# A change to a kernel

A Trainium2 kernel in Tile for eight cores. Each change is traced through the code before it is run; then its result is given, and at the end why.

## The inputs

From the reference program:

~~~python
D_MODEL = 1024
BATCH = 1
SEQ = 512
DEPTH = 1
CTX_LEN = 256
GRID_W = 64
N_ATTN_HEADS = 16
QK_NOPE_DIM = 64
QK_ROPE_DIM = 32
V_HEAD_DIM = 64
Q_LORA_RANK = 384
KV_LORA_RANK = 256
ROPE_THETA = 10000.0
Q_BLOCK = 128
ATTN_SCALE = (QK_NOPE_DIM + QK_ROPE_DIM) ** -0.5
N_SSD_HEADS = 16
SSD_HEAD_DIM = 64
SSD_GROUPS = 2
HEADS_PER_GROUP = N_SSD_HEADS // SSD_GROUPS
SSD_STATE = 128
SSD_CONV = 5
SSD_CHUNK = 128
D_INNER = N_SSD_HEADS * SSD_HEAD_DIM
GN = SSD_GROUPS * SSD_STATE
XBC_WIDTH = D_INNER + 2 * GN
ATTN_WIDTH = N_ATTN_HEADS * V_HEAD_DIM
MIX_WIDTH = ATTN_WIDTH + D_INNER
D_FF = 2816
FFN_CONV = 3
N_MOD = 6
EPS = 1e-6
IN_SPLITS = (Q_LORA_RANK, KV_LORA_RANK, QK_ROPE_DIM, D_INNER, XBC_WIDTH, 2 * N_SSD_HEADS)
IN_WIDTH = sum(IN_SPLITS)
IN_OFFSETS = tuple(int(o) for o in np.cumsum(IN_SPLITS)[:-1])
kernel_name = "hybrid_mla_ssd_diffusion_layer"
~~~

## The kernel

This version passes the check below. Parts that the changes do not touch are left out, as marked.

~~~python
from contextlib import ExitStack
import ml_dtypes
import numpy as np
import concourse.bass as bass
from concourse import mybir
BF = mybir.dt.bfloat16
F32 = mybir.dt.float32
AF = mybir.ActivationFunctionType
ALU = mybir.AluOpType
AXX = mybir.AxisListType.X
GROUPS = [list(range(8))]
AX = ("core_a", "core_b", "hbm")
EPS = 1e-6
ATTN_SCALE = 96 ** -0.5
# ... lines 15 to 26 left out
C_I, C_TRF, C_TRB, C_SLF, C_SLB, C_MNF, C_MNB, C_NI, C_PAIR, C_NTF, C_NTB = [128 * i for i in range(11)]
# ... lines 28 to 63 left out
def kernel(tc, ins, outs):
    nc = tc.nc
    out = outs[0]
    V, S, P, T, SP = nc.vector, nc.scalar, nc.gpsimd, nc.tensor, nc.sync
    es = ExitStack()
    with es:
# ... lines 70 to 74 left out
        def tl(name, shape, dt=BF):
            if name in SHARE:
                return cur[0].tile(shape, dt, name=name, tag=SHARE[name])
            return (sb if name in PERM else cur[0]).tile(shape, dt, name=name)
        def pt1(name, dt=F32):
            return ps1.tile([128, 512] if dt == F32 else [128, 1024], dt, name=name, tag="p1")
        def pt2(name, dt=F32):
            return ps2.tile([128, 1024] if dt == F32 else [128, 2048], dt, name=name, tag="p2")
# ... lines 83 to 86 left out
        hM = tl("hM", [128, 8, 512])
        hC = tl("hC", [128, 8, 256])
        wA = tl("wA", [128, 8, 128])
        wB = tl("wB", [128, 8, 128])
        wX = tl("wX", [128, 8, 128])
        wZ = tl("wZ", [128, 8, 128])
        preBC = tl("preBC", [128, 776])
        preX = tl("preX", [128, 776])
        dgX = tl("dgX", [128, 5, 128])
        dgB = tl("dgB", [128, 5, 32])
# ... lines 97 to 100 left out
        krt = tl("krt", [128, 2, 512])
        dtS = tl("dtS", [128, 768], F32)
        m01g = tl("m01g", [128, 8, 32], F32)
        m01s = tl("m01s", [128, 32], F32)
        wm1 = tl("wm1", [128, 4096])
        xts = [tl(f"xt{i}", [128, 3, 1024]) for i in range(2)]
        def xt(t):
# ... lines 108 to 114 stand in the diff
        SP.dma_start(out=xt(0), in_=ins["x"][0, 0:128, :])
# ... lines 116 to 125 stand in the diff
            SP.dma_start(out=xt(t), in_=ins["ctx"][0, 128 * t - 512:128 * t - 384, :])
        pid = SP.partition_id()
        wi = ins["w_in"][0].rearrange("(k p) c -> p k c", p=128)
        SP.dma_start(out=wA[:, :, 64:96], in_=wi[:, :, 640:672])
        SP.dma_start(out=wA[:, :, 0:32], in_=wi[:, :, bass.ds(pid * 32 + 384, 32)])
        SP.dma_start(out=wA[:, :, 32:64], in_=wi[:, :, bass.ds(pid * 32 + 2720, 32)])
# ... lines 132 to 149 stand in the diff
        rtab = nc.inline_tensor(_rope_pack(), name="rtab")
        SP.dma_start(out=rope[:], in_=rtab[:, :])
        for g in range(2):
            SP.dma_start(out=wZ[:, :, 64 * g:64 * g + 64], in_=wi[:, :, bass.ds(pid * 64 + 672 + 512 * g, 64)])
        wkv_raw = tl("wkv_raw", [128, 2, 256])
        wkvv = ins["w_kv_up"][0].rearrange("(r j p) c -> r j p c", r=8, j=2)
        for j in range(2):
            SP.dma_start(out=wkv_raw[:, j, :], in_=wkvv[:, j, :, bass.ds(pid * 256, 256)])
# ... lines 158 to 161 left out
        SP.dma_start(out=cst[:, 128:C_N], in_=ctab[:, 128:C_N])
        woS = tl("woS", [128, 8, 1024])
        woA = tl("woA", [128, 8, 1024])
        wu = tl("wu", [128, 8, 704])
        ident = cst[:, C_I:C_I + 128]
        ones = tl("ones", [128, 512])
        eps = tl("eps", [128, 1], F32)
        one1 = tl("one1", [128, 1], F32)
        gpad = tl("gpad", [128, 3, 514])
        vx = tl("vx", [128, 6, 2, 128])
        kT = [tl(f"kT{h}", [97, 768]) for h in range(2)]
        qT = [tl(f"qT{h}", [97, 512]) for h in range(2)]
        V.memset(ones[:], 1.0)
        V.memset(eps[:], EPS)
        V.memset(one1[:], 1.0)
        def warm(n, w=512):
            pdum = pt1("pdum")
# ... lines 179 to 191 stand in the diff
        V.tensor_tensor(cs[:], ce[:], cT[:], op=ALU.mult)
# ... lines 193 to 269 stand in the diff
        V.tensor_tensor(m01[:], m01[:], bm[:, 0:16].unsqueeze(2).to_broadcast([128, 16, 2]), op=ALU.add)
        V.scalar_tensor_tensor(out=sc[:], in0=m01[:, 8:16, :], scalar=1.0, in1=n_mixpre.unsqueeze(2).to_broadcast([128, 8, 2]),
                               op0=ALU.add, op1=ALU.mult)
        def modul(eng, o, i, k, e):
            if eng is S:
# ... lines 275 to 309 stand in the diff
        pcBC = pt1("pcBC")
        for k in range(5):
            T.matmul(pcBC[32:64, :], lhsT=dgB[32:64, k, :], rhs=preBC[32:64, k:k + 512], start=(k == 0), stop=(k == 4))
            T.matmul(pcBC[96:128, :], lhsT=dgB[96:128, k, :], rhs=preBC[96:128, k:k + 512], start=(k == 0), stop=(k == 4))
        for k in range(5):
            T.matmul(pcBC[64:96, 0:256], lhsT=dgB[32:64, k, :], rhs=preBC[32:64, 516 + k:772 + k], start=(k == 0), stop=(k == 4))
        for k in range(8):
            T.matmul(pX[:, 512:768], lhsT=wX[:, k, :], rhs=hC[:, k, :], start=(k == 0), stop=(k == 7))
        S.activation(out=dtS[96:128, :], in_=pA[96:128, 0:768], func=AF.Copy)
        S.activation(out=sB[32:64, 0:512], in_=pcBC[32:64, :], func=AF.Silu, bias=cwB[32:64, 5:6])
        S.activation(out=sC[96:128, :], in_=pcBC[96:128, :], func=AF.Silu, bias=cwB[96:128, 5:6])
        S.activation(out=sB[32:64, 512:768], in_=pcBC[64:96, 0:256], func=AF.Silu, bias=cwB[64:96, 5:6])
# ... lines 322 to 326 left out
        for k in range(8):
            T.matmul(pZ[:], lhsT=wZ[:, k, :], rhs=hM[:, k, :], start=(k == 0), stop=(k == 7))
        TOK = [512, 640, 0, 128, 256, 384]
        pd = pt1("pd")
        for c in range(6):
            T.matmul(pd[:, 4 * c:4 * c + 4], lhsT=dtS[96:128, TOK[c]:TOK[c] + 128], rhs=sel[96:128, :], start=True, stop=True)
        pxc = pt2("pxc")
        OFF = [516, 644, 0, 128, 256, 384]
        for c in range(6):
# ... lines 336 to 342 stand in the diff
        S.activation(out=xs[:].rearrange("p c d -> p (c d)"), in_=pxc[:, 0:768], func=AF.Silu)
        S.preload_act_table_set(SET_LNEXP)
        ckvG = tl("ckvG", [128, 2, 768])
        cqG = tl("cqG", [128, 3, 512])
        BG = tl("BG", [128, 2, 768])
        CG = tl("CG", [128, 2, 512])
# ... lines 349 to 351 left out
        na = tl("na", [128, 6, 4], F32)
        dt = tl("dt", [128, 6, 4], F32)
        aB = tl("aB", [128, 6, 4])
        eA = tl("eA", [128, 4], F32)
# ... lines 356 to 361 left out
        dI = tl("dI", [128, 2, 128])
        block2 = tc.collective(replica_groups=GROUPS, shared_outs=[ckvG[:], cqG[:], BG[:], CG[:], m25g[:]], sems=5)
        cc = block2.__enter__()
        for n, (dst, src, j) in enumerate(((cqG, cqS[:], 3), (ckvG, ckvS[:], 2), (BG, sB[32:64, :], 2), (CG, sC[96:128, :], 2))):
            inc = cc.remote_dma_broadcast_einops(dst[:], src, remote_sem=cc.sems[n], repeat="R (j p) f -> S (R p) j f", sizes={"j": j})
            cc.wait_inc(cc.sems[n], inc, acquire=[dst[:]])
        P.tensor_tensor(kT[0][64:96, 0:512], krt[64:96, 0, :], krt[64:96, 1, :], op=ALU.add)
# ... lines 369 to 382 stand in the diff
        wkv = tl("wkv", [128, 2, 2, 128])
# ... lines 384 to 407 stand in the diff
        S.activation(out=rk[:], in_=rk32[:], func=AF.Exp, scale=-0.5)
        pdc = pt1("pdc")
        aF, aBk = aB[:, :, 0:2], aB[:, :, 2:4]
        T.matmul(pdc[:, 0:12], lhsT=cst[:, C_SLF:C_SLF + 128], rhs=aF, start=True, stop=True)
        T.matmul(pdc[:, 12:24], lhsT=cst[:, C_SLB:C_SLB + 128], rhs=aBk, start=True, stop=True)
# ... lines 413 to 448 stand in the diff
            for j in range(3):
                T.matmul(pq[:], lhsT=wq[:, j, h, :], rhs=cqG[:, j, :], start=(j == 0), stop=(j == 2))
# ... lines 451 to 492 stand in the diff
                T.matmul(pmr[96:97, 128 * qt:128 * qt + 128], lhsT=mx[:, h, qt:qt + 1], rhs=cst[:, C_NI:C_NI + 128], start=True, stop=True)
            S.activation(out=qT[h][96:97, :], in_=pmr[96:97, :], func=AF.Copy)
        queries(0)
        pv = pt2("pv")
        for c in range(6):
# ... lines 498 to 523 stand in the diff
        fcw = tl("fcw", [128, 3, 3])
        fcb = tl("fcb", [128, 3])
        fw = ins["ffn_conv_w"][0].rearrange("k c -> c k")
        fb = ins["ffn_conv_b"][0].rearrange("(c o) -> c o", o=1)
        with nc.allow_non_contiguous_dma(reason="small"):
# ... lines 529 to 534 stand in the diff
        CL = ([0, 1, 2, 3, 4], [1, 0, 5, 4, 3])
        pS5 = pt1("pS5")
        pS = []
        for d in range(2):
            pSd = pt1("pSd")
            pS.append([pSd[:, 128 * n:128 * n + 128] for n in range(4)] + [pS5[:, 128 * d:128 * d + 128]])
            for n, c in enumerate(CL[d]):
                for j in range(2):
                    for g in range(2):
                        T.matmul(pS[d][n][64 * g:64 * g + 64, 64 * j:64 * j + 64],
                                 lhsT=BTk[:, c, j, 64 * g:64 * g + 64], rhs=xdd[d][:, c, g, :], start=True, stop=True)
        def chain(d):
            V.tensor_copy(h0[d][:], pS[d][0])
            prev = h0[d][:]
            for n in range(1, 5):
                nxt = H[d][:, (n - 1 if d == 0 else 4 - n), :]
# ... lines 551 to 603 stand in the diff
            cs_ = slice(128 * c, 128 * c + 128)
            seq = []
            for g in range(2):
                gs = slice(64 * g, 64 * g + 64)
                seq.append([(xs[:, 2 + c, gs], dI[:, g, :])]
                           + [(xd[d][:, c, g, :], W[d][g][:, cs_]) for d in range(2)]
                           + [(Hb[d][gs, c, j, :], CE[d][gs, j, cs_]) for d in range(2) for j in range(2)])
# ... lines 611 to 618 left out
        ssdG = tl("ssdG", [128, 8, 64])
        atG = tl("atG", [128, 8, 64])
        with tc.collective(replica_groups=GROUPS, shared_outs=[ssdG[:], atG[:]], sems=2) as cc:
            for n, (dst, src) in enumerate(((ssdG, ssdS), (atG, atS))):
                inc = cc.remote_dma_broadcast_einops(dst[:], src[:].rearrange("p (s t) -> p s t", s=8), remote_sem=cc.sems[n],
                                                     rearrange="R p S t -> S p R t")
                cc.wait_inc(cc.sems[n], inc, acquire=[dst[:]])
# ... lines 626 to 632 left out
        V.scalar_tensor_tensor(out=s1[:], in0=m25[:, 16:24], scalar=1.0, in1=n_ffnpre, op0=ALU.add, op1=ALU.mult)
# ... lines 634 to 645 left out
        for i in range(3):
            n = SZ[i]
            P.tensor_tensor(dgF[0:n, i, :, 0:n], ident[0:n, 0:n].unsqueeze(1).to_broadcast([n, 3, n]),
                            fcw[0:n, i, :].unsqueeze(2).to_broadcast([n, 3, n]), op=ALU.mult)
        eph.close()
        cur[0] = es.enter_context(tc.sbuf_pool(name="late", bufs=1, reuse_waits="tile"))
        wd = [tl(f"wd{i}", [128, 8, 1024]) for i in range(3)]
        wdv = ins["w_down"][0].rearrange("(r q) c -> q r c", r=8)
        for i in range(3):
            for h in range(2):
                P.dma_start(out=wd[i][0:SZ[i], 4 * h:4 * h + 4, :],
                             in_=wdv[128 * i:128 * i + SZ[i], 4 * h:4 * h + 4, :])
# ... lines 658 to 664 stand in the diff
                T.matmul(pssd[64 * h:64 * h + 64, 0:1], lhsT=sqs[:, r, :], rhs=ones[:, 0:1], start=(r == 0), stop=(r == 7))
        S.activation(out=st[:, 3:4], in_=pssd[:, 0:1], func=AF.Ln, scale=1.0 / 1024, bias=eps[:])
        S.activation(out=st[:, 4:5], in_=st[:, 3:4], func=AF.Exp, scale=-0.5)
        pmS = pt1("pmS")
        for r in range(8):
            for h in range(2):
                T.matmul(pmS[64 * h:64 * h + 64, :], lhsT=ssdW[:, r, :], rhs=woS[:, r, 512 * h:512 * h + 512], start=(r == 0), stop=(r == 7))
        mS = tl("mS", [128, 512], F32)
        V.tensor_scalar(out=mS[:], in0=pmS[:], scalar1=st[:, 4:5], scalar2=None, op0=ALU.mult)
# ... lines 674 to 690 left out
        V.scalar_tensor_tensor(out=x2[:], in0=mxg[:], scalar=r1, in1=xr[:], op0=ALU.mult, op1=ALU.add)
        r2 = rms_col(x2[:], 8)
        x2n = tl("x2n", [128, 512])
        V.tensor_scalar(out=x2n[:], in0=x2[:], scalar1=r2, scalar2=None, op0=ALU.mult)
# ... lines 695 to 705 left out
        with tc.collective(replica_groups=GROUPS, shared_outs=[h2G[:]], sems=1) as cc:
            inc = cc.remote_dma_broadcast_einops(h2G[:], h2s[:].rearrange("p j h t -> p (j h t)"), remote_sem=cc.sems[0], repeat="R p f -> S p R f")
            cc.wait_inc(cc.sems[0], inc, acquire=[h2G[:]])
# ... lines 709 to 722 left out
        with tc.collective(replica_groups=GROUPS, shared_outs=[a[:] for a in acG], sems=3) as cc:
            for i in range(3):
# ... lines 725 to 732 left out
                inc = cc.remote_dma_broadcast_einops(acG[i][0:n], act[0:n, i, :].rearrange("p (s t) -> p s t", s=8),
                                                     remote_sem=cc.sems[i], rearrange="R p S t -> S p R t")
                cc.wait_inc(cc.sems[i], inc, acquire=[acG[i][0:n]])
# ... lines 736 to 747 left out
        V.scalar_tensor_tensor(out=yb[:], in0=yo[:], scalar=r3, in1=x2[:], op0=ALU.mult, op1=ALU.add)
        oG = tl("oG", [128, 8, 512])
        with tc.collective(replica_groups=GROUPS, shared_outs=[oG[:]], sems=1) as cc:
            inc = cc.remote_dma_broadcast_einops(oG[:], yb[:], remote_sem=cc.sems[0], repeat="R p f -> S p R f")
            cc.wait_inc(cc.sems[0], inc, acquire=[oG[:]])
        for h, eng in ((0, SP), (1, S)):
            eng.dma_start(out=out[0].rearrange("(r t) c -> t r c", t=64)[:, :, 512 * h:512 * h + 512], in_=oG[64 * h:64 * h + 64, :, :])
~~~

## The check

Each version is built for the chip and then run in the instruction-level simulator with its race detector on. The run must end, and the outputs must be finite and agree with the reference within bounds. A version can fail by a data race, a semaphore race, a deadlock, NaN or inf, wrong values, a read of memory that it has not written, or a refusal by the build. The simulator fills memory that was never written with NaN and refuses most reads of bytes that still belong to an earlier tile. Tile gives a tile its slot at its first write; tiles of one tag take their slots in the order in which the code first writes them, while other ready work may be reordered; a deadlock over slots is found when the kernel is built.

## Change 1, to the kernel above

~~~diff
--- before.py
+++ after.py
@@ -108,7 +108,7 @@
             return xts[t // 3][:, t % 3, :]
         cT = tl("cT", [128, 2])
         cst = tl("cst", [128, C_N])
-        va_rows = tl("va_rows", [80, 128])
+        va_rows = tl("va_rows", [93, 128])
         ctab = nc.inline_tensor(_const_pack(), name="ctab")
         SP.dma_start(out=cT[:, 0:1], in_=ins["c"].rearrange("o k -> k o"))
         SP.dma_start(out=cT[:, 1:2], in_=ins["c_ctx"].rearrange("(k o) -> k o", o=1))
@@ -116,10 +116,6 @@
         SP.dma_start(out=wm0[:], in_=ins["w_mod"][0, :, 0:2048])
         SP.dma_start(out=cst[:, 0:128], in_=ctab[:, 0:128])
         SP.dma_start(out=xt(1), in_=ins["x"][0, 128:256, :])
-        va_src = [ins["b_mod"][0].rearrange("(a b) -> a b", b=128)]
-        va_src += [ins[k][0].rearrange("(a b) -> a b", b=128) for k in ("mix_pre_norm", "ffn_pre_norm", "mix_post_norm", "ffn_post_norm")]
-        for n, (a, b) in enumerate(((0, 48), (48, 56), (56, 64), (64, 72), (72, 80))):
-            S.dma_start(out=va_rows[a:b, :], in_=va_src[n])
         for t in (2, 3):
             SP.dma_start(out=xt(t), in_=ins["x"][0, 128 * t:128 * t + 128, :])
         for t in (4, 5):
@@ -132,18 +128,6 @@
         SP.dma_start(out=wA[:, :, 96:128], in_=wi[:, :, 3232:3264])
         SP.dma_start(out=wB[:, :, 0:48], in_=wi[:, :, bass.ds(pid * 48, 48)])
         SP.dma_start(out=wB[:, :, 96:128], in_=wi[:, :, bass.ds(pid * 32 + 2976, 32)])
-        cwB = tl("cwB", [128, 6])
-        cwX = tl("cwX", [128, 5])
-        xbrow = tl("xbrow", [1, 128])
-        scw = ins["ssd_conv_w"][0].rearrange("k c -> c k")
-        scb = ins["ssd_conv_b"][0].rearrange("(c o) -> c o", o=1)
-        scbr = ins["ssd_conv_b"]
-        with nc.allow_non_contiguous_dma(reason="small"):
-            SP.dma_start(out=cwB[32:64, 0:5], in_=scw[bass.ds(pid * 32 + 1024, 32), :])
-            SP.dma_start(out=cwB[32:64, 5:6], in_=scb[bass.ds(pid * 32 + 1024, 32), :])
-            SP.dma_start(out=cwB[64:96, 5:6], in_=scb[bass.ds(pid * 32 + 1024, 32), :])
-            SP.dma_start(out=cwB[96:128, 0:5], in_=scw[bass.ds(pid * 32 + 1280, 32), :])
-            SP.dma_start(out=cwB[96:128, 5:6], in_=scb[bass.ds(pid * 32 + 1280, 32), :])
         for g in range(2):
             SP.dma_start(out=wX[:, :, 64 * g:64 * g + 64], in_=wi[:, :, bass.ds(pid * 64 + 1696 + 512 * g, 64)])
         rope = tl("rope", [128, 1024])
@@ -179,13 +163,35 @@
             for i in range(n):
                 T.matmul(pdum[:, 0:w], lhsT=ones[:, 0:128], rhs=ones[:, 0:w], start=True, stop=True)
         warm(11)
+        for h in range(2):
+            V.memset(kT[h][96:97, :], 1.0)
+        V.memset(vx[:], 1.0)
+        V.memset(wB[:, :, 48:64], 0.0)
+        for t in (preBC, preX):
+            for a, b in ((0, 2), (514, 518), (774, 776)):
+                V.memset(t[:, a:b], 0.0)
+        V.memset(gpad[:, :, 0:1], 0.0)
+        V.memset(gpad[:, :, 513:514], 0.0)
         junk = tl("junk", [128, 1024])
         junkV = tl("junkV", [128, 1024])
         st = tl("st", [128, 16], F32)
-        rs = tl("rs", [128, 18], F32)
+        rs = tl("rs", [128, 24], F32)
         ce = tl("ce", [128, 2], F32)
         cs = tl("cs", [128, 2])
+        cw5 = tl("cw5", [6, 192])
+        hvr = tl("hvr", [1, 12])
+        sel = tl("sel", [128, 4], F32)
         dg = [tl(f"dg{t}", [128, 128]) for t in range(6)]
+        ppid = P.partition_id()
+        block1 = tc.collective(replica_groups=GROUPS, shared_outs=[m01g[:]], sems=1)
+        cc = block1.__enter__()
+        va_src = [ins["b_mod"][0].rearrange("(a b) -> a b", b=128)]
+        va_src += [ins[k][0].rearrange("(a b) -> a b", b=128) for k in ("mix_pre_norm", "ffn_pre_norm", "mix_post_norm", "ffn_post_norm")]
+        for n, (a, b) in enumerate(((0, 48), (48, 56), (56, 64), (64, 72), (72, 80))):
+            P.dma_start(out=va_rows[a:b, :], in_=va_src[n])
+        P.dma_start(out=va_rows[80:83, :].rearrange("j (r p) -> j r p", r=8), in_=ins["q_norm"][0].rearrange("(r j p) -> j r p", r=8, j=3))
+        P.dma_start(out=va_rows[83:85, :].rearrange("j (r p) -> j r p", r=8), in_=ins["kv_norm"][0].rearrange("(r j p) -> j r p", r=8, j=2))
+        P.dma_start(out=va_rows[85:93, :].rearrange("r (g p) -> r g p", g=2), in_=ins["ssd_norm"][0].rearrange("(g r p) -> r g p", g=2, r=8))
         S.activation(out=ce[:], in_=cT[:], func=AF.Exp, scale=-1.0)
         V.tensor_scalar(out=ce[:], in0=ce[:], scalar1=1.0, scalar2=None, op0=ALU.add)
         V.reciprocal(ce[:], ce[:])
@@ -193,77 +199,67 @@
         pm = pt1("pm")
         for j in range(16):
             T.matmul(pm[:, 2 * j:2 * j + 2], lhsT=wm0[:, 128 * j:128 * j + 128], rhs=cs[:], start=True, stop=True)
-        def sq(t):
-            if t % 2 == 0:
-                S.activation(out=junk[:], in_=xt(t), func=AF.Square, accum_out=rs[:, t:t + 1])
-            else:
-                V.tensor_tensor_reduce(out=junkV[:], in0=xt(t), in1=xt(t), scale=1.0, scalar=0.0, op0=ALU.mult, op1=ALU.add,
-                                       accum_out=rs[:, t:t + 1])
-        sq(0)
+        S.activation(out=junk[:], in_=xt(0), func=AF.Square, accum_out=rs[:, 0:1])
         V.tensor_copy(m01s[:], pm[:, 0:32])
-        with tc.collective(replica_groups=GROUPS, shared_outs=[m01g[:]], sems=1) as cc:
-            inc = cc.remote_dma_broadcast_einops(m01g[:], m01s[:], remote_sem=cc.sems[0], repeat="R p f -> S p R f")
-            cc.wait_inc(cc.sems[0], inc, acquire=[m01g[:]])
-        P.memset(wB[:, :, 48:64], 0.0)
+        inc = cc.remote_dma_broadcast_einops(m01g[:], m01s[:], remote_sem=cc.sems[0], repeat="R p f -> S p R f")
+        cc.wait_inc(cc.sems[0], inc, acquire=[m01g[:]])
+        scw, scb = ins["ssd_conv_w"][0], ins["ssd_conv_b"]
+        for a, w, m, o in ((128, 32, 32, 1024), (160, 32, 32, 1280), (0, 64, 64, 0), (64, 64, 64, 512)):
+            P.dma_start(out=cw5[0:5, a:a + w], in_=scw[:, bass.ds(ppid * m + o, w)])
+            P.dma_start(out=cw5[5:6, a:a + w], in_=scb[0:1, bass.ds(ppid * m + o, w)])
         for t0 in (0, 16):
             P.tensor_scalar(out=wB[:, :, 64 + t0:72 + t0], in0=wA[:, :, 72 + t0:80 + t0], scalar1=-1.0, scalar2=None, op0=ALU.mult)
             P.tensor_copy(wB[:, :, 72 + t0:80 + t0], wA[:, :, 64 + t0:72 + t0])
-        for t in (preBC, preX):
-            for a, b in ((0, 2), (514, 518), (774, 776)):
-                P.memset(t[:, a:b], 0.0)
-        P.memset(gpad[:, :, 0:1], 0.0)
-        P.memset(gpad[:, :, 513:514], 0.0)
-        for q in (32, 96):
-            P.tensor_tensor(dgB[q:q + 32, :, :], ident[q:q + 32, q:q + 32].unsqueeze(1).to_broadcast([32, 5, 32]),
-                            cwB[q:q + 32, 0:5].unsqueeze(2).to_broadcast([32, 5, 32]), op=ALU.mult)
-        ppid = P.partition_id()
-        with nc.allow_non_contiguous_dma(reason="small"):
-            for g in range(2):
-                P.dma_start(out=cwX[64 * g:64 * g + 64, :], in_=scw[bass.ds(ppid * 64 + 512 * g, 64), :])
-                P.dma_start(out=xbrow[0:1, 64 * g:64 * g + 64], in_=scbr[0:1, bass.ds(ppid * 64 + 512 * g, 64)])
-        sel = tl("sel", [128, 4], F32)
+        block1.__exit__(None, None, None)
         seltab = nc.inline_tensor(_sel_pack(), name="seltab")
         P.dma_start(out=sel[96:128, :], in_=seltab[bass.ds(ppid, 1), :, :].rearrange("o a b -> (o a) b"))
-        hv = tl("hv", [128, 3, 4])
         dtb = ins["ssd_dt_bias"][0].rearrange("d (g r) -> r d g", g=2)
         alg = ins["ssd_a_log"][0].rearrange("d (g r) -> r d g", g=2)
         dsk = ins["ssd_d"].rearrange("o (g r) -> r o g", g=2)
         with nc.allow_non_contiguous_dma(reason="small"):
-            P.dma_start(out=hv[:, 0:1, :].rearrange("p o (d g) -> p o d g", g=2), in_=dtb[bass.ds(ppid, 1), :, :].partition_broadcast(128))
-            P.dma_start(out=hv[:, 1:2, :].rearrange("p o (d g) -> p o d g", g=2), in_=alg[bass.ds(ppid, 1), :, :].partition_broadcast(128))
-            P.dma_start(out=hv[:, 2:3, 0:2], in_=dsk[bass.ds(ppid, 1), 0, :].partition_broadcast(128))
-        qnv = tl("qnv", [128, 5])
-        with nc.allow_non_contiguous_dma(reason="small"):
-            for j in range(3):
-                P.dma_start(out=qnv[:, j:j + 1], in_=ins["q_norm"][0].rearrange("(r j p) -> j r p", r=8, j=3)[j].unsqueeze(2))
-            for j in range(2):
-                P.dma_start(out=qnv[:, 3 + j:4 + j], in_=ins["kv_norm"][0].rearrange("(r j p) -> j r p", r=8, j=2)[j].unsqueeze(2))
-        P.tensor_tensor(dgX[:], ident.unsqueeze(1).to_broadcast([128, 5, 128]), cwX[:].unsqueeze(2).to_broadcast([128, 5, 128]), op=ALU.mult)
-        for h in range(2):
-            P.memset(kT[h][96:97, :], 1.0)
-        P.memset(vx[:], 1.0)
-        pva = pt1("pva", BF)
-        T.transpose(pva[:, 0:80], va_rows[:], ident[0:80, 0:80])
-        va = tl("va", [128, 80], F32)
-        bm, n_mixpre, n_ffnpre, n_mixpost, n_ffnpost = (va[:, a:a + n] for a, n in ((0, 48), (48, 8), (56, 8), (64, 8), (72, 8)))
+            P.dma_start(out=hvr[:, 0:4].rearrange("p (o d g) -> p o d g", o=1, g=2), in_=dtb[bass.ds(ppid, 1), :, :].unsqueeze(0))
+            P.dma_start(out=hvr[:, 4:8].rearrange("p (o d g) -> p o d g", o=1, g=2), in_=alg[bass.ds(ppid, 1), :, :].unsqueeze(0))
+            P.dma_start(out=hvr[:, 8:10], in_=dsk[bass.ds(ppid, 1), 0, :])
+        pva = pt1("pva")
+        T.matmul(pva[:, 0:93], lhsT=va_rows[:], rhs=ident[0:93, 0:93], start=True, stop=True)
+        va = tl("va", [128, 93], F32)
+        bm, n_mixpre, n_ffnpre, n_mixpost, n_ffnpost, qnv, snv = (
+            va[:, a:a + n] for a, n in ((0, 48), (48, 8), (56, 8), (64, 8), (72, 8), (80, 5), (85, 8)))
         k01, k23 = pt2("k01"), pt2("k23")
         xk = [k01[:, 0:512], k01[:, 512:1024], k23[:, 0:512], k23[:, 512:1024]] + [pt1(f"xk{k}")[:] for k in range(4, 8)]
         KO = [4, 0, 1, 5, 2, 3, 6, 7]
-        def rstd(t):
-            S.activation(out=rs[:, 6 + t:8 + t], in_=rs[:, t:t + 2], func=AF.Ln, scale=1.0 / 1024, bias=eps[:])
-            S.activation(out=rs[:, 12 + t:14 + t], in_=rs[:, 6 + t:8 + t], func=AF.Exp, scale=-0.5)
-            for e in (t, t + 1):
+        def sq_split(t):
+            S.activation(out=junk[:, 0:512], in_=xt(t)[:, 0:512], func=AF.Square, accum_out=rs[:, 18:19])
+            V.tensor_tensor_reduce(out=junkV[:, 0:512], in0=xt(t)[:, 512:1024], in1=xt(t)[:, 512:1024], scale=1.0, scalar=0.0,
+                                   op0=ALU.mult, op1=ALU.add, accum_out=rs[:, 19:20])
+            V.tensor_tensor(rs[:, t:t + 1], rs[:, 18:19], rs[:, 19:20], op=ALU.add)
+        def rstd(t, n=1):
+            S.activation(out=rs[:, 6 + t:6 + t + n], in_=rs[:, t:t + n], func=AF.Ln, scale=1.0 / 1024, bias=eps[:])
+            S.activation(out=rs[:, 12 + t:12 + t + n], in_=rs[:, 6 + t:6 + t + n], func=AF.Exp, scale=-0.5)
+            for e in range(t, t + n):
                 V.tensor_scalar(out=dg[e][:], in0=ident, scalar1=rs[:, 12 + e:13 + e], scalar2=None, op0=ALU.mult)
-        sq(1)
-        sq(2)
-        for t in (0, 2):
-            if t == 2:
-                sq(3)
-                V.tensor_copy(va[:], pva[:, 0:80])
-            rstd(t)
-            for e in (t, t + 1):
-                for k in KO:
-                    T.matmul(xk[k][:, 128 * e:128 * e + 128], lhsT=xt(e)[:, 128 * k:128 * k + 128], rhs=dg[e][:], start=True, stop=True)
+        def xtr(e):
+            for k in KO:
+                T.matmul(xk[k][:, 128 * e:128 * e + 128], lhsT=xt(e)[:, 128 * k:128 * k + 128], rhs=dg[e][:], start=True, stop=True)
+        def warm_xk(n, a):
+            for i in range(n):
+                T.matmul(xk[7][:, a:512], lhsT=ones[:, 0:128], rhs=ones[:, a:512], start=True, stop=True)
+        warm_xk(3, 0)
+        rstd(0)
+        xtr(0)
+        warm_xk(5, 128)
+        V.tensor_copy(va[:], pva[:, 0:93])
+        sq_split(1)
+        rstd(1)
+        xtr(1)
+        warm_xk(2, 256)
+        sq_split(2)
+        rstd(2)
+        xtr(2)
+        warm_xk(4, 384)
+        sq_split(3)
+        rstd(3)
+        xtr(3)
         m01 = tl("m01", [128, 16, 2], F32)
         sc = tl("sc", [128, 8, 2], F32)
         V.tensor_reduce(m01[:].rearrange("p a b -> p (a b)"), m01g[:].rearrange("p r j -> p j r"), axis=AXX, op=ALU.add)
@@ -275,35 +271,59 @@
                 S.activation(out=o, in_=i, func=AF.Identity, scale=sc[:, k, e:e + 1], bias=m01[:, k, e:e + 1])
             else:
                 V.tensor_scalar(out=o, in0=i, scalar1=sc[:, k, e:e + 1], scalar2=m01[:, k, e:e + 1], op0=ALU.mult, op1=ALU.add)
+        S.activation(out=junk[:], in_=xt(4), func=AF.Square, accum_out=rs[:, 4:5])
         for n, k in enumerate(KO):
-            if n == 4:
-                sq(4)
-                sq(5)
-            modul((S, V)[n % 2], hM[:, k, :], xk[k], k, 0)
-        rstd(4)
+            modul((V, S)[n % 2], hM[:, k, :], xk[k], k, 0)
+            if n == 3:
+                sq_split(5)
+        rstd(4, 2)
         pA = pt2("pA")
         pB = pt1("pB")
         for n, k in enumerate(KO):
             T.matmul(pA[:, 0:512], lhsT=wA[:, k, :], rhs=hM[:, k, :], start=(n == 0), stop=(n == 7))
             T.matmul(pB[:], lhsT=wB[:, k, :], rhs=hM[:, k, :], start=(n == 0), stop=(n == 7))
+        pX = pt2("pX")
+        pcs = []
+        for q in range(3):
+            pc = pt1("pc")
+            pcs.append(pc)
+            for k in (2 * q, 2 * q + 1):
+                for e in (4, 5):
+                    T.matmul(pc[:, 256 * (k % 2) + 128 * e - 512:256 * (k % 2) + 128 * e - 384], lhsT=xt(e)[:, 128 * k:128 * k + 128], rhs=dg[e][:],
+                             start=True, stop=True)
+        for k in range(8):
+            T.matmul(pX[:, 0:512], lhsT=wX[:, k, :], rhs=hM[:, k, :], start=(k == 0), stop=(k == 7))
         S.activation(out=preBC[96:128, 2:514], in_=pB[96:128, :], func=AF.Copy)
         V.tensor_tensor(krt[64:96, 1, :], pB[64:96, :], rope[64:96, 512:1024], op=ALU.mult)
         S.activation(out=cqS[:], in_=pB[0:48, :], func=AF.Copy)
-        V.tensor_copy(preBC[32:64, 2:514], pA[32:64, 0:512])
-        pX = pt2("pX")
-        for q in range(4):
-            pc = pt1("pc")
-            if q == 3:
-                for k in range(8):
-                    T.matmul(pX[:, 0:512], lhsT=wX[:, k, :], rhs=hM[:, k, :], start=(k == 0), stop=(k == 7))
-            for o in range(2):
-                k = 2 * q + o
-                for e in (4, 5):
-                    T.matmul(pc[:, 256 * o + 128 * e - 512:256 * o + 128 * e - 384], lhsT=xt(e)[:, 128 * k:128 * k + 128], rhs=dg[e][:],
-                             start=True, stop=True)
-                modul((S, V)[k % 2], hC[:, k, :], pc[:, 256 * o:256 * o + 256], k, 1)
+        pc = pt1("pc")
+        pcs.append(pc)
+        for k in (6, 7):
+            for e in (4, 5):
+                T.matmul(pc[:, 256 * (k % 2) + 128 * e - 512:256 * (k % 2) + 128 * e - 384], lhsT=xt(e)[:, 128 * k:128 * k + 128], rhs=dg[e][:],
+                         start=True, stop=True)
+        for k in range(8):
+            modul((S, V)[k % 2], hC[:, k, :], pcs[k // 2][:, 256 * (k % 2):256 * (k % 2) + 256], k, 1)
+            if k == 1:
+                V.tensor_copy(preBC[32:64, 2:514], pA[32:64, 0:512])
         for k in range(8):
             T.matmul(pA[:, 512:768], lhsT=wA[:, k, :], rhs=hC[:, k, :], start=(k == 0), stop=(k == 7))
+        pcw = pt1("pcw")
+        T.matmul(pcw[:, 0:6], lhsT=cw5[:, 0:128], rhs=ident[0:6, 0:6], start=True, stop=True)
+        for q, a in ((32, 128), (64, 128), (96, 160)):
+            T.matmul(pcw[q:q + 32, 8:14], lhsT=cw5[:, a:a + 32], rhs=ident[0:6, 0:6], start=True, stop=True)
+        T.matmul(pcw[:, 16:28], lhsT=ones[0:1, 0:128], rhs=hvr[:], start=True, stop=True)
+        cwX = tl("cwX", [128, 6], F32)
+        cwB = tl("cwB", [128, 6], F32)
+        hv = tl("hv", [128, 3, 4], F32)
+        V.tensor_copy(cwX[:], pcw[:, 0:6])
+        for q, n in ((32, 32), (64, 64)):
+            V.tensor_copy(cwB[q:q + n, :], pcw[q:q + n, 8:14])
+        V.tensor_copy(hv[:].rearrange("p a b -> p (a b)"), pcw[:, 16:28])
+        for q in (32, 96):
+            P.tensor_tensor(dgB[q:q + 32, :, :], ident[q:q + 32, q:q + 32].unsqueeze(1).to_broadcast([32, 5, 32]),
+                            cwB[q:q + 32, 0:5].unsqueeze(2).to_broadcast([32, 5, 32]), op=ALU.mult)
+        P.tensor_tensor(dgX[:], ident.unsqueeze(1).to_broadcast([128, 5, 128]), cwX[:, 0:5].unsqueeze(2).to_broadcast([128, 5, 128]), op=ALU.mult)
         V.tensor_copy(preBC[32:64, 518:774], pA[32:64, 512:768])
         V.tensor_copy(ckvS[:], pA[0:32, 0:768])
         S.preload_act_table_set(SET_SILU)
@@ -336,7 +356,7 @@
             o = pxc[:, 128 * c:128 * c + 128]
             for k in range(5):
                 T.matmul(o, lhsT=preX[:, OFF[c] + k:OFF[c] + k + 128], rhs=dgX[:, k, :], start=(k == 0), stop=False)
-            T.matmul(o, lhsT=ones[0:1, 0:128], rhs=xbrow[:], start=False, stop=True)
+            T.matmul(o, lhsT=ident[0:6, 5:6].to_broadcast([6, 128]), rhs=cw5[:, 0:128], start=False, stop=True)
         sz = tl("sz", [128, 512])
         S.activation(out=sz[:], in_=pZ[:], func=AF.Silu)
         xs = tl("xs", [128, 6, 128])
@@ -369,14 +389,15 @@
         P.tensor_copy(kT[1][64:96, :], kT[0][64:96, :])
         for q in range(2):
             P.dma_start(out=wm1[:, 2048 * q:2048 * q + 2048], in_=ins["w_mod"][0, :, 2048 + 2048 * q:4096 + 2048 * q])
-        snv = tl("snv", [128, 8])
-        with nc.allow_non_contiguous_dma(reason="small"):
-            for g in range(2):
-                P.dma_start(out=snv[64 * g:64 * g + 64, :],
-                            in_=ins["ssd_norm"][0, 512 * g:512 * g + 512].rearrange("(r p) -> p r", p=64))
         for g in range(2):
             P.dma_start(out=woS[64 * g:64 * g + 64, :, :],
                         in_=ins["w_out"][0, 1024 + 512 * g:1536 + 512 * g, :].rearrange("(r p) c -> p r c", p=64))
+        for h in range(2):
+            P.dma_start(out=woA[:, 4 * h:4 * h + 4, :],
+                        in_=ins["w_out"][0, 512 * h:512 * h + 512, :].rearrange("(r p) c -> p r c", p=128))
+        xr = tl("xr", [128, 512])
+        for h in range(2):
+            P.dma_start(out=xr[64 * h:64 * h + 64, :], in_=ins["x"][0, bass.ds(ppid * 64, 64), 512 * h:512 * h + 512])
         wq = tl("wq", [128, 3, 2, 128])
         wqr = wq_raw[:].rearrange("p j (h c) -> p j h c", h=2)
         nqn = tl("nqn", [128, 5], F32)
@@ -384,24 +405,28 @@
         for j in range(2):
             V.tensor_scalar(out=wkv[:, j, :, :].rearrange("p e (h c) -> p e h c", h=2),
                             in0=wkv_raw[:, j, :].rearrange("p (h e c) -> p e h c", h=2, e=2), scalar1=qnv[:, 3 + j:4 + j], scalar2=None, op0=ALU.mult)
+        V.tensor_scalar(out=nqn[:], in0=qnv, scalar1=-1.0, scalar2=None, op0=ALU.mult)
+        for j in range(3):
+            V.tensor_scalar(out=wq[:, j, :, 0:96], in0=wqr[:, j, :, :], scalar1=qnv[:, j:j + 1], scalar2=None, op0=ALU.mult)
+            rin = wqr[:, j, :, 64:96].rearrange("p h (t s e) -> p h t s e", t=2, s=2)
+            rout = wq[:, j, :, 96:128].rearrange("p h (t s e) -> p h t s e", t=2, s=2)
+            V.tensor_scalar(out=rout[:, :, :, 0, :], in0=rin[:, :, :, 1, :], scalar1=nqn[:, j:j + 1], scalar2=None, op0=ALU.mult)
+            V.tensor_scalar(out=rout[:, :, :, 1, :], in0=rin[:, :, :, 0, :], scalar1=qnv[:, j:j + 1], scalar2=None, op0=ALU.mult)
         V.tensor_tensor(u[:], pd[:, 0:24].rearrange("p (c q) -> p c q", q=4), hv[:, 0:1, :].to_broadcast([128, 6, 4]), op=ALU.add)
         V.scalar_tensor_tensor(out=na[:], in0=u[:], scalar=-1.0, in1=u[:], op0=ALU.mult, op1=ALU.min)
+        S.activation(out=eA[:], in_=hv[:, 1, :], func=AF.Exp)
+        S.activation(out=na[:], in_=na[:], func=AF.Exp)
+        S.activation(out=na[:], in_=na[:], func=AF.Ln, bias=one1[:])
         sqk = tl("sqk", [128, 2, 768])
         V.tensor_tensor(sqk[:], ckvG[:], ckvG[:], op=ALU.mult)
         pk2 = pt2("pk2")
         for j in range(2):
             T.matmul(pk2[:, 0:512], lhsT=ones[:, 0:128], rhs=sqk[:, j, 0:512], start=(j == 0), stop=(j == 1))
             T.matmul(pk2[:, 512:768], lhsT=ones[:, 0:128], rhs=sqk[:, j, 512:768], start=(j == 0), stop=(j == 1))
-        S.activation(out=eA[:], in_=hv[:, 1, :], func=AF.Exp)
-        S.activation(out=na[:], in_=na[:], func=AF.Exp)
-        S.activation(out=na[:], in_=na[:], func=AF.Ln, bias=one1[:])
+        V.scalar_tensor_tensor(out=dt[:], in0=u[:], scalar=0.0, in1=na[:], op0=ALU.max, op1=ALU.add)
+        V.scalar_tensor_tensor(out=aB[:], in0=dt[:], scalar=-1.0, in1=eA[:].unsqueeze(1).to_broadcast([128, 6, 4]), op0=ALU.mult, op1=ALU.mult)
         sqq = tl("sqq", [128, 3, 512])
         V.tensor_tensor(sqq[:], cqG[:], cqG[:], op=ALU.mult)
-        pq2 = pt1("pq2")
-        for j in range(3):
-            T.matmul(pq2[:], lhsT=ones[:, 0:128], rhs=sqq[:, j, :], start=(j == 0), stop=(j == 2))
-        V.scalar_tensor_tensor(out=dt[:], in0=u[:], scalar=0.0, in1=na[:], op0=ALU.max, op1=ALU.add)
-        V.scalar_tensor_tensor(out=aB[:], in0=dt[:], scalar=-1.0, in1=eA[:].unsqueeze(1).to_broadcast([128, 6, 4]), op0=ALU.mult, op1=ALU.mult)
         rk32 = tl("rk32", [128, 768], F32)
         rk = tl("rk", [128, 768])
         S.activation(out=rk32[:], in_=pk2[:, 0:768], func=AF.Ln, scale=1.0 / 256, bias=eps[:])
@@ -413,36 +438,53 @@
         aV = aB[:].rearrange("p c (d g) -> p c d g", g=2)
         for g in range(2):
             T.matmul(pdc[64 * g:64 * g + 64, 24:36], lhsT=ones[:, 0:64], rhs=aV[:, :, :, g], start=True, stop=True)
+        pq2 = pt1("pq2")
+        for j in range(3):
+            T.matmul(pq2[:], lhsT=ones[:, 0:128], rhs=sqq[:, j, :], start=(j == 0), stop=(j == 2))
+        W = [[tl(f"W{d}{g}", [128, 512]) for g in range(2)] for d in range(2)]
+        E = [tl(f"E{d}", [128, 512]) for d in range(2)]
+        TR, NT, MN = (C_TRF, C_TRB), (C_NTF, C_NTB), (C_MNF, C_MNB)
+        def seg_mm(d, g):
+            tr, nt, mn = (cst[:, q[d]:q[d] + 128] for q in (TR, NT, MN))
+            pw = pt1("pw")
+            T.matmul(pw[:], lhsT=ident, rhs=mn.unsqueeze(1).to_broadcast([128, 4, 128]), start=True, stop=False)
+            for c in range(4):
+                q = 2 * d + g
+                acol = aB[:, 2 + c, q:q + 1]
+                o = pw[:, 128 * c:128 * c + 128]
+                T.matmul(o, lhsT=acol.to_broadcast([128, 128]), rhs=tr, start=False, stop=False)
+                T.matmul(o, lhsT=nt, rhs=acol.to_broadcast([128, 128]), start=False, stop=(c == 3))
+            return pw
+        def cum_mm(d):
+            pe = pt1("pe")
+            tr = cst[:, TR[d]:TR[d] + 128]
+            for c in range(4):
+                for g in range(2):
+                    T.matmul(pe[64 * g:64 * g + 64, 128 * c:128 * c + 128], lhsT=aB[:, 2 + c, 2 * d + g:2 * d + g + 1].to_broadcast([128, 64]),
+                             rhs=tr, start=True, stop=True)
+            return pe
+        def exp_to(dst, src):
+            S.activation(out=dst[:], in_=src[:], func=AF.Exp)
+        pw00, pw01 = seg_mm(0, 0), seg_mm(0, 1)
         S.activation(out=dec[:], in_=pdc[:, 0:36], func=AF.Exp)
         rq32 = tl("rq32", [128, 512], F32)
         rq = tl("rq", [128, 512])
         S.activation(out=rq32[:], in_=pq2[:], func=AF.Ln, scale=1.0 / 384, bias=eps[:])
         S.activation(out=rq[:], in_=rq32[:], func=AF.Exp, scale=-0.5)
-        V.tensor_scalar(out=nqn[:], in0=qnv[:], scalar1=-1.0, scalar2=None, op0=ALU.mult)
-        for j in range(3):
-            V.tensor_scalar(out=wq[:, j, :, 0:96], in0=wqr[:, j, :, :], scalar1=qnv[:, j:j + 1], scalar2=None, op0=ALU.mult)
-            for t0 in (0, 16):
-                V.tensor_scalar(out=wq[:, j, :, 96 + t0:104 + t0], in0=wqr[:, j, :, 72 + t0:80 + t0], scalar1=nqn[:, j:j + 1], scalar2=None, op0=ALU.mult)
-                V.tensor_scalar(out=wq[:, j, :, 104 + t0:112 + t0], in0=wqr[:, j, :, 64 + t0:72 + t0], scalar1=qnv[:, j:j + 1], scalar2=None, op0=ALU.mult)
         ckn = tl("ckn", [128, 2, 768])
         V.tensor_tensor(ckn[:], ckvG[:], rk[:].unsqueeze(1).to_broadcast([128, 2, 768]), op=ALU.mult)
         for d in range(2):
             V.tensor_tensor(dtd[:, d, :, :], dec[:, 12 * d:12 * d + 12].rearrange("p (c g) -> p c g", g=2), dt[:, :, 2 * d:2 * d + 2], op=ALU.mult)
-        BTk = tl("BTk", [128, 6, 2, 128])
-        pbt = pt2("pbt", BF)
-        for c in range(6):
-            for j in range(2):
-                n = 2 * c + j
-                T.transpose(pbt[:, 128 * n:128 * n + 128], BG[:, j, TOK[c]:TOK[c] + 128], ident)
-        BTf = BTk[:].rearrange("p c j n -> p (c j n)")
+        qtab = tl("qtab", [128, 512])
+        V.tensor_tensor(qtab[:], rq[:], rope[:, 0:512], op=ALU.mult)
+        exp_to(W[0][0], pw00)
         pk = pt2("pk")
         for j in range(2):
             T.matmul(pk[:, 0:512], lhsT=wkv[:, j, 0, :], rhs=ckn[:, j, 0:512], start=(j == 0), stop=(j == 1))
             T.matmul(pk[:, 512:768], lhsT=wkv[:, j, 0, :], rhs=ckn[:, j, 512:768], start=(j == 0), stop=(j == 1))
+        exp_to(W[0][1], pw01)
         S.activation(out=kT[0][0:64, :], in_=pk[0:64, 0:768], func=AF.Copy)
         S.activation(out=kT[1][0:64, :], in_=pk[64:128, 0:768], func=AF.Copy)
-        S.activation(out=BTf[:], in_=pbt[:, 0:1536], func=AF.Copy)
-        qtab = tl("qtab", [128, 512])
         qt2 = tl("qt2", [128, 2, 512])
         def queries(h):
             pq = pt1("pq")
@@ -451,42 +493,18 @@
             V.tensor_tensor(qT[h][0:96, :], pq[0:96, :], qtab[0:96, :], op=ALU.mult)
             V.tensor_tensor(qt2[64:96, h, :], pq[96:128, :], qtab[96:128, :], op=ALU.mult)
             V.tensor_tensor(qT[h][64:96, :], qT[h][64:96, :], qt2[64:96, h, :], op=ALU.add)
-        V.tensor_tensor(qtab[:], rq[:], rope[:, 0:512], op=ALU.mult)
         def mk_xdd(eng, d):
             eng.tensor_tensor(xdd[d][:], xsv, dtd[:, d, :, :].unsqueeze(3).to_broadcast([128, 6, 2, 64]), op=ALU.mult)
-        mk_xdd(P, 1)
         for d in range(2):
             P.tensor_tensor(xd[d][:], xsv[:, 2:6], dt[:, 2:6, 2 * d:2 * d + 2].unsqueeze(3).to_broadcast([128, 4, 2, 64]), op=ALU.mult)
-        for g in range(2):
-            P.tensor_scalar(out=dI[:, g, :], in0=ident, scalar1=hv[:, 2, g:g + 1], scalar2=None, op0=ALU.mult)
-        W = [[tl(f"W{d}{g}", [128, 512]) for g in range(2)] for d in range(2)]
-        E = [tl(f"E{d}", [128, 512]) for d in range(2)]
-        TR, NT, MN = (C_TRF, C_TRB), (C_NTF, C_NTB), (C_MNF, C_MNB)
-        def decays(d):
-            tr, nt, mn = (cst[:, q[d]:q[d] + 128] for q in (TR, NT, MN))
-            for g in range(2):
-                pw = pt1("pw")
-                T.matmul(pw[:], lhsT=ident, rhs=mn.unsqueeze(1).to_broadcast([128, 4, 128]), start=True, stop=False)
-                for c in range(4):
-                    q = 2 * d + g
-                    acol = aB[:, 2 + c, q:q + 1]
-                    o = pw[:, 128 * c:128 * c + 128]
-                    T.matmul(o, lhsT=acol.to_broadcast([128, 128]), rhs=tr, start=False, stop=False)
-                    T.matmul(o, lhsT=nt, rhs=acol.to_broadcast([128, 128]), start=False, stop=(c == 3))
-                S.activation(out=W[d][g][:], in_=pw[:], func=AF.Exp)
-            pe = pt1("pe")
-            for c in range(4):
-                for g in range(2):
-                    T.matmul(pe[64 * g:64 * g + 64, 128 * c:128 * c + 128], lhsT=aB[:, 2 + c, 2 * d + g:2 * d + g + 1].to_broadcast([128, 64]),
-                             rhs=tr, start=True, stop=True)
-            S.activation(out=E[d][:], in_=pe[:], func=AF.Exp)
+        for d in range(2):
+            mk_xdd(P, d)
         mx = tl("mx", [128, 2, 4])
-        def scores_max(h):
-            for qt in range(4):
-                pss = pt2("pss")
-                T.matmul(pss[:, 0:512], lhsT=qT[h][0:96, 128 * qt:128 * qt + 128], rhs=kT[h][0:96, 0:512], start=True, stop=True)
-                T.matmul(pss[:, 512:768], lhsT=qT[h][0:96, 128 * qt:128 * qt + 128], rhs=kT[h][0:96, 512:768], start=True, stop=True)
-                V.reduce_max(mx[:, h, qt:qt + 1], pss[:, 0:768], axis=AXX)
+        def score_max(h, qt):
+            pss = pt2("pss")
+            T.matmul(pss[:, 0:512], lhsT=qT[h][0:96, 128 * qt:128 * qt + 128], rhs=kT[h][0:96, 0:512], start=True, stop=True)
+            T.matmul(pss[:, 512:768], lhsT=qT[h][0:96, 128 * qt:128 * qt + 128], rhs=kT[h][0:96, 512:768], start=True, stop=True)
+            V.reduce_max(mx[:, h, qt:qt + 1], pss[:, 0:768], axis=AXX)
         def negm(h):
             pmr = pt1("pmr")
             for qt in range(4):
@@ -498,26 +516,42 @@
             for j in range(2):
                 T.matmul(pv[:, 128 * c:128 * c + 128], lhsT=ckn[:, j, 128 * c:128 * c + 128], rhs=wkv[:, j, 1, :], start=(j == 0), stop=(j == 1))
         pvv = pv[:, 0:768].rearrange("p (c h e) -> p c h e", c=6, h=2)
+        S.activation(out=vx[:, :, 0, 0:64], in_=pvv[:, :, 0, :], func=AF.Copy)
         S.activation(out=vx[:, :, 1, 64:128], in_=pvv[:, :, 1, :], func=AF.Copy)
-        S.activation(out=vx[:, :, 0, 0:64], in_=pvv[:, :, 0, :], func=AF.Copy)
-        decays(0)
-        scores_max(0)
+        cb = [tl(f"cb{g}", [128, 512]) for g in range(2)]
+        def cbs(g):
+            pcb = pt1("pcb")
+            gs = slice(64 * g, 64 * g + 64)
+            for c in range(4):
+                for j in range(2):
+                    T.matmul(pcb[:, 128 * c:128 * c + 128], lhsT=BG[gs, j, 128 * c:128 * c + 128], rhs=CG[gs, j, 128 * c:128 * c + 128],
+                             start=(j == 0), stop=(j == 1))
+            S.activation(out=cb[g][:], in_=pcb[:], func=AF.Copy)
+        score_max(0, 0)
+        score_max(0, 1)
+        pe0 = cum_mm(0)
+        exp_to(E[0], pe0)
+        cbs(0)
+        score_max(0, 2)
+        cbs(1)
+        score_max(0, 3)
+        CE = [tl(f"CE{d}", [128, 2, 512]) for d in range(2)]
+        def mk_ce(eng, d):
+            eng.tensor_tensor(CE[d][:], CG[:], E[d][:].unsqueeze(1).to_broadcast([128, 2, 512]), op=ALU.mult)
+        mk_ce(P, 0)
+        for g in range(2):
+            P.tensor_tensor(W[0][g][:], W[0][g][:], cb[g][:], op=ALU.mult)
+        for g in range(2):
+            P.tensor_scalar(out=dI[:, g, :], in0=ident, scalar1=hv[:, 2, g:g + 1], scalar2=None, op0=ALU.mult)
         queries(1)
-        mk_xdd(V, 0)
-        negm(0)
         pm2 = pt1("pm2")
         for j in range(32):
             T.matmul(pm2[:, j:j + 1], lhsT=wm1[:, 128 * j:128 * j + 128], rhs=cs[:, 0:1], start=True, stop=True)
+        negm(0)
         V.tensor_copy(m25s[:], pm2[:, 0:32])
         inc = cc.remote_dma_broadcast_einops(m25g[:], m25s[:], remote_sem=cc.sems[4], repeat="R p f -> S p R f")
         cc.wait_inc(cc.sems[4], inc, acquire=[m25g[:]])
         block2.__exit__(None, None, None)
-        for h in range(2):
-            P.dma_start(out=woA[:, 4 * h:4 * h + 4, :],
-                        in_=ins["w_out"][0, 512 * h:512 * h + 512, :].rearrange("(r p) c -> p r c", p=128))
-        xr = tl("xr", [128, 512])
-        for h in range(2):
-            P.dma_start(out=xr[64 * h:64 * h + 64, :], in_=ins["x"][0, bass.ds(ppid * 64, 64), 512 * h:512 * h + 512])
         wuv = ins["w_up"][0].rearrange("(k p) c -> p k c", p=128)
         for h in range(2):
             P.dma_start(out=wu[:, :, 352 * h:352 * h + 352], in_=wuv[:, :, bass.ds(ppid * 352 + 2816 * h, 352)])
@@ -529,6 +563,51 @@
             for i in range(3):
                 SP.dma_start(out=fcw[0:SZ[i], i, :], in_=fw[bass.ds(pid * 352 + 128 * i, SZ[i]), :])
                 SP.dma_start(out=fcb[0:SZ[i], i:i + 1], in_=fb[bass.ds(pid * 352 + 128 * i, SZ[i]), :])
+        PT = [tl(f"PT{h}", [128, 6, 512]) for h in range(2)]
+        atS = tl("atS", [128, 512])
+        rec = tl("rec", [128, 2, 512], F32)
+        def prob1(h, c):
+            pst = pt1("pst1")
+            T.matmul(pst[:], lhsT=kT[h][:, 128 * c:128 * c + 128], rhs=qT[h][:], start=True, stop=True)
+            S.activation(out=PT[h][:, c, :], in_=pst[:], func=AF.Exp, scale=ATTN_SCALE)
+        def prob2(h, c2):
+            pst = pt2("pst")
+            for e in range(2):
+                c = 2 * c2 + e
+                T.matmul(pst[:, 512 * e:512 * e + 512], lhsT=kT[h][:, 128 * c:128 * c + 128], rhs=qT[h][:], start=True, stop=True)
+            S.activation(out=PT[h][:, 2 * c2:2 * c2 + 2, :].rearrange("p a b -> p (a b)"), in_=pst[:], func=AF.Exp, scale=ATTN_SCALE)
+        def pv_out(h, po):
+            for c in range(6):
+                T.matmul(po[:], lhsT=vx[:, c, h, :], rhs=PT[h][:, c, :], start=(c == 0), stop=(c == 5))
+        def finish_head(h, po):
+            num = slice(64 * h, 64 * h + 64)
+            den = slice(64 - 64 * h, 128 - 64 * h)
+            S.activation(out=rec[num, 0, :], in_=po[den, :], func=AF.Ln)
+            S.activation(out=rec[num, 1, :], in_=rec[num, 0, :], func=AF.Exp, scale=-1.0)
+            V.tensor_tensor(atS[num, :], po[num, :], rec[num, 1, :], op=ALU.mult)
+        score_max(1, 0)
+        prob1(0, 0)
+        prob1(0, 1)
+        score_max(1, 1)
+        prob1(0, 2)
+        prob1(0, 3)
+        score_max(1, 2)
+        prob1(0, 4)
+        prob1(0, 5)
+        score_max(1, 3)
+        BTk = tl("BTk", [128, 6, 2, 128])
+        pbt = pt2("pbt", BF)
+        for c in range(6):
+            for j in range(2):
+                n = 2 * c + j
+                T.transpose(pbt[:, 128 * n:128 * n + 128], BG[:, j, TOK[c]:TOK[c] + 128], ident)
+        BTf = BTk[:].rearrange("p c j n -> p (c j n)")
+        S.activation(out=BTf[:], in_=pbt[:, 0:1536], func=AF.Copy)
+        pe1 = cum_mm(1)
+        exp_to(E[1], pe1)
+        for g in range(2):
+            exp_to(W[1][g], seg_mm(1, g))
+        negm(1)
         H = [tl(f"H{d}", [128, 4, 128], F32) for d in range(2)]
         Hb = [tl(f"Hb{d}", [128, 4, 2, 64]) for d in range(2)]
         h0 = [tl(f"h0{d}", [128, 128], F32) for d in range(2)]
@@ -551,53 +630,15 @@
                 V.scalar_tensor_tensor(out=nxt, in0=prev, scalar=dtot[:, CL[d][n], d:d + 1], in1=pS[d][n], op0=ALU.mult, op1=ALU.add)
                 prev = nxt
             P.tensor_copy(Hb[d][:].rearrange("p c j e -> p (c j e)"), H[d][:].rearrange("p c e -> p (c e)"))
-        cb = [tl(f"cb{g}", [128, 512]) for g in range(2)]
-        PT = [tl(f"PT{h}", [128, 6, 512]) for h in range(2)]
-        atS = tl("atS", [128, 512])
-        rec = tl("rec", [128, 2, 512], F32)
-        def prob(h, c2):
-            pst = pt2("pst")
-            for e in range(2):
-                c = 2 * c2 + e
-                T.matmul(pst[:, 512 * e:512 * e + 512], lhsT=kT[h][:, 128 * c:128 * c + 128], rhs=qT[h][:], start=True, stop=True)
-            S.activation(out=PT[h][:, 2 * c2:2 * c2 + 2, :].rearrange("p a b -> p (a b)"), in_=pst[:], func=AF.Exp, scale=ATTN_SCALE)
-        def pv_out(h, po):
-            for c in range(6):
-                T.matmul(po[:], lhsT=vx[:, c, h, :], rhs=PT[h][:, c, :], start=(c == 0), stop=(c == 5))
-        def finish_head(h, po):
-            num = slice(64 * h, 64 * h + 64)
-            den = slice(64 - 64 * h, 128 - 64 * h)
-            S.activation(out=rec[num, 0, :], in_=po[den, :], func=AF.Ln)
-            S.activation(out=rec[num, 1, :], in_=rec[num, 0, :], func=AF.Exp, scale=-1.0)
-            V.tensor_tensor(atS[num, :], po[num, :], rec[num, 1, :], op=ALU.mult)
-        def cbs(g):
-            pcb = pt1("pcb")
-            gs = slice(64 * g, 64 * g + 64)
-            for c in range(4):
-                for j in range(2):
-                    T.matmul(pcb[:, 128 * c:128 * c + 128], lhsT=BG[gs, j, 128 * c:128 * c + 128], rhs=CG[gs, j, 128 * c:128 * c + 128],
-                             start=(j == 0), stop=(j == 1))
-            S.activation(out=cb[g][:], in_=pcb[:], func=AF.Copy)
-        decays(1)
-        scores_max(1)
-        for g in range(2):
-            cbs(g)
+        po0 = pt1("po0")
+        pv_out(0, po0)
         for c2 in range(3):
-            prob(0, c2)
-        negm(1)
-        CE = [tl(f"CE{d}", [128, 2, 512]) for d in range(2)]
-        for g in range(2):
-            P.tensor_tensor(W[0][g][:], W[0][g][:], cb[g][:], op=ALU.mult)
+            prob2(1, c2)
         chain(0)
         chain(1)
-        po0 = pt1("po0")
-        pv_out(0, po0)
-        for d in range(2):
-            V.tensor_tensor(CE[d][:], CG[:], E[d][:].unsqueeze(1).to_broadcast([128, 2, 512]), op=ALU.mult)
+        mk_ce(V, 1)
         for g in range(2):
             V.tensor_tensor(W[1][g][:], W[1][g][:], cb[g][:], op=ALU.mult)
-        for c2 in range(3):
-            prob(1, c2)
         finish_head(0, po0)
         py = pt1("py")
         for c in range(4):
@@ -658,7 +699,7 @@
         sqs = tl("sqs", [128, 8, 64])
         V.tensor_tensor(sqs[:], ssdG[:], ssdG[:], op=ALU.mult)
         ssdW = tl("ssdW", [128, 8, 64])
-        V.tensor_tensor(ssdW[:], ssdG[:], snv[:].unsqueeze(2).to_broadcast([128, 8, 64]), op=ALU.mult)
+        V.tensor_tensor(ssdW[:], ssdG[:], snv.unsqueeze(2).to_broadcast([128, 8, 64]), op=ALU.mult)
         pssd = pt1("pssd")
         for r in range(8):
             for h in range(2):
~~~

### Trace

1. The diff, hunk by hunk.
   - Hunk 1 widens `va_rows` to [93,128].
   - Hunks 2 and 3 remove the S-queue loads of `va_rows`, and remove `cwB`, `cwX` and `xbrow` with their loads.
   - Hunk 4 moves memsets to V and widens `rs` to 24. It adds `cw5` [6,192], `hvr` [1,12] and an early `sel`, enters `block1` by hand, and issues `va_rows` loads on P.
   - Hunk 5 splits the sum of squares, loads `cw5` and `hvr`, replaces the transpose by a matmul into fp32 `pva`, cuts `qnv` and `snv` from `va`, and adds `warm_xk`.
   - Hunk 6 reorders `pA`, `pB`, `pX` and `pc`, and adds `pcw` (tag p1), which fills `cwX`, `cwB` and `hv`.
   - Hunk 7 takes the bias row from `cw5`.
   - Hunk 8 removes the old `snv` and moves up the `woA` and `xr` loads.
   - Hunks 9 to 13 reorder dt, the decays (`seg_mm`, `cum_mm`), scores, `cb`, `CE`, `prob1`/`prob2`, `BTk` and the chains.
   - The last hunk uses `snv` as an AP.

2. `va_rows`: are all 93 rows written, with the old meaning? Rows 0..79 come from the same five sources. Row 80+j, column 16r+p gets `q_norm[48r+16j+p]`; the old `qnv[16r+p, j]` held the same element. Rows 83 and 84 do likewise with `kv_norm`, 8·2·16 = 256. Row 85+r, column 64g+p gets `ssd_norm[512g+64r+p]`, which is the old `snv[64g+p, r]`. The matmul with `ident[0:93,0:93]` puts row n into column n of `pva`, and `V.tensor_copy(va[:], pva[:, 0:93])` covers `va`. The slices 72..80, 80..85 and 85..93 fit. Closed.

3. Slots of tag p1 up to the eight `xk`: the pool's bufs line is left out. With two banks per p2 tile and `k01`, `k23` live together, p2 takes at least four of the eight banks, so p1 has at most four. First writes run `pdum`, `pm`, `pva`, `xk7` (by `warm_xk(3, 0)`), `xk4`, `xk5`, `xk6`. With four slots `xk6` needs the slot of `pva`, so its matmul in `xtr(0)` waits for the copy into `va`. That V copy follows `dg[0]`, and needs only the `pva` matmul, which stands earlier on T. `dg[0]` needs `rs` from S and `ident`, which an SP load fills. No cycle follows.

4. Does `warm_xk` damage finished columns? `xtr(0)` writes `xk[7][:, 0:128]`, then `warm_xk(5, 128)` writes columns 128:512 with `start=True`. The Trainium skill's PSUM page says such a matmul clears written-bits of the bank, not data. Columns 0:128 keep their values, and each later `xtr(e)` uses `start=True, stop=True`, so it overwrites the ones. The trips a = 256 and a = 384 behave alike. Closed.

5. `rs`: `sq_split(1)` writes 18 and 19, then column 1. `rstd(1)` reads column 1, and writes 7 and 13. `rstd(4, 2)` reads 4 and 5, written by the S square of `xt(4)` and by `sq_split(5)`. The last column used is 19 of 24. Closed.

6. `cw5`: are all 6×192 elements written? The loop covers columns 128:160, 160:192, 0:64 and 64:128, rows 0:5 and row 5:6 for each. That is complete. `pcw[:, 0:6]` gives x-channel taps and bias. `pcw[32:64]` and `pcw[64:96]` use columns 128:160, `pcw[96:128]` uses 160:192. The copies to `cwB[32:64]` and `cwB[64:128]` read columns 8:14 of exactly those partitions. In `pxc`, `ident[0:6, 5:6]` selects row 5, the bias. Closed.

7. `hvr`: is all of [1,12] written before its read? The writes are `out=hvr[:, 0:4]...` (dt bias, 2·2 elements), `out=hvr[:, 4:8]...` (a_log, 2·2) and `out=hvr[:, 8:10]` (`dsk`, o=1 by g=2). That makes 4 + 4 + 2 = 10 columns. The read is `T.matmul(pcw[:, 16:28], lhsT=ones[0:1, 0:128], rhs=hvr[:], start=True, stop=True)`, with 28 − 16 = 12 columns. Columns 10 and 11 are read.

8. Could anything else write columns 10:12? `hvr` is created in hunk 4. From there to the `pcw` matmul the text is hunks 4, 5 and 6 and the printed lines between them, with no line left out. The added memsets touch `kT`, `vx`, `wB`, `preBC`, `preX` and `gpad`; none names `hvr`. No writer exists.

9. Was this harmless before? The old `hv` [128,3,4] also had, of `hv[:, 2:3, :]`, only `hv[:, 2:3, 0:2]` written, but every use read `hv[:, 0:1, :]`, `hv[:, 1, :]` or `hv[:, 2, g:g + 1]` with g below 2. The two spare columns were never touched. Now the matmul streams them, and `V.tensor_copy(hv[...], pcw[:, 16:28])` copies the result into `hv[:, 2, 2:4]`. With NaN fill the products in `pcw[:, 26:28]` are NaN. They would not reach the outputs, since nothing uses `hv[:, 2, 2:4]`. The read itself is still of memory never written, on every core and every schedule.

10. `pc` and `pB` in p1: first writes after the `xk` are `pB`, `pc` for q = 0, 1, 2, then the fourth `pc`, then `pcw`. With four slots the fourth `pc` can need the slot of `pB`, whose three readers stand before it and need nothing from it. `pcw` waits for early `modul` calls. No cycle.

11. Attention part: `pdc`, `pq2`, `pw00`, `pw01` fill four slots; `pq` of `queries(0)` takes that of `pdc` after `dec` on S, which stands before it in the code. Later `pS5`, two `pSd` and `po0` are four; `py` takes one after its reader. `E[0]` and `cb` are written before `mk_ce(P, 0)` and the P products, which use SBUF operands only. Each `E` and `W` is written before its use. `rout` over t, s, e with e = 8 addresses the same 8-column groups as the removed loops.

12. Ranking: the one certain fault is the 12-column read of a 10-column-written `hvr`, met at the `pcw` matmul. It needs no unusual timing. Whether it is reported as an unwritten read or as NaN at that instruction is the remaining doubt. The unwritten read is the earlier event, so the forecast is a failure by a read of never-written memory.

Verdict before the run: it reads memory that it has not written, or goes out of bounds (chance of passing: 10 in 100).

### Result

The version read memory that it had not written, or went out of bounds.

~~~text
concourse.bass_interp.WorkerFailure: Worker process crashed during simulation: 1 (exit code 1), 2 (exit code 1), 3 (exit code 1), 4 (exit code 1), 5 (exit code 1), 6 (exit code 1), 7 (exit code 1), 8 (exit code 1)
Worker 1 raised RuntimeError: Attempt to read data for sbuf tensor hvr_212 (id: 53) accessed memory that's partially uninitialized
(The other workers' errors are in this exception's `raised`, and on stderr.)
~~~

## Trying a fix

Step 7 found this fault: the partly uninitialized sbuf tensor `hvr_212` is its `hvr`, and all eight workers fail. The repair must keep unwritten columns out of the `pcw` matmul; narrowing it and the `hv` copy to ten columns needs no filler write.

~~~diff
--- before.py
+++ after.py
@@ -313,5 +313,5 @@
         for q, a in ((32, 128), (64, 128), (96, 160)):
             T.matmul(pcw[q:q + 32, 8:14], lhsT=cw5[:, a:a + 32], rhs=ident[0:6, 0:6], start=True, stop=True)
-        T.matmul(pcw[:, 16:28], lhsT=ones[0:1, 0:128], rhs=hvr[:], start=True, stop=True)
+        T.matmul(pcw[:, 16:26], lhsT=ones[0:1, 0:128], rhs=hvr[:, 0:10], start=True, stop=True)
         cwX = tl("cwX", [128, 6], F32)
         cwB = tl("cwB", [128, 6], F32)
@@ -320,5 +320,5 @@
         for q, n in ((32, 32), (64, 64)):
             V.tensor_copy(cwB[q:q + n, :], pcw[q:q + n, 8:14])
-        V.tensor_copy(hv[:].rearrange("p a b -> p (a b)"), pcw[:, 16:28])
+        V.tensor_copy(hv[:].rearrange("p a b -> p (a b)")[:, 0:10], pcw[:, 16:26])
         for q in (32, 96):
             P.tensor_tensor(dgB[q:q + 32, :, :], ident[q:q + 32, q:q + 32].unsqueeze(1).to_broadcast([32, 5, 32]),
~~~

The matmul now reads only the ten columns that the three loads write, and the copy reads only the ten columns that the matmul writes. The last two elements of `hv` stay unwritten, but its printed uses stop at `hv[:, 2, 1]`. No space or slot is added. The remaining risk is a second fault in the reordered attention part, which the crash at the `pcw` matmul would have hidden. A pass is likely. Chance of passing: 84 in 100.

The patched version passed the check.

The pass confirms that the ten-column read and copy let every worker run to the end with outputs within bounds; the patched version was not run on a chip. The patch cures the fault: the unwritten columns are no longer read, and no order, write or space is added. It gives up no part of the change. The run also rules out the second fault that the forecast feared.

## Why change 1 failed

The deciding rule is the stated check's: a version can fail by a read of memory that it has not written, as this matmul's read of `hvr` is, whether or not an output depends on it. Before the change the spare columns were in no operand.

On a chip the old lines would put stale products only in `pcw[:, 26:28]` and then `hv[:, 2, 2:4]`. The printed uses are `hv[:, 0:1, :]`, `hv[:, 1, :]` and `hv[:, 2, g:g + 1]` with g of 0 or 1, so no output depends on them; by the code, only the checker objects (not run on a chip).

The trace in hindsight. The forecast was right, by the real cause. Steps 7 and 8 decided it, and step 9 holds on the harmless use before the change. The result settles the doubt of step 12: the unwritten read was reported, not NaN.

Step 1 is false in two places, neither of which bears on the verdict. The diff has 15 hunks, and the calls `chain(0)` and `chain(1)` are moved in the fourteenth, so the reordering it lists spans hunks 9 to 14, not 9 to 13. The loads of `cwX` and `xbrow` stood on P and are removed in hunk 5; hunk 3 removes only their tiles, and `cwB` with its loads.

Steps 3, 10 and 11 assume four slots for p1, since the line that sets the count is left out. The patched version keeps those lines and passed, so the doubts about slots close there.

To carry over. When separate small loads are gathered into one row tile that a matmul then reads whole, add up the columns that the loads write and compare them with the tile's width. Padding that was harmless while only slices were read becomes an unwritten read.
